# A change to a kernel

A Trainium2 kernel in raw Bass. Each change is traced through the code before it is run; then its result is given, and at the end why.

## The inputs

From the reference program:

~~~python
D_MODEL = 1024
BATCH = 1
SEQ = 256
DEPTH = 2
N_MIXERS = 2
N_POOL_LAYERS = (DEPTH + 1) // 2
N_MOBA_LAYERS = DEPTH // 2
POOL_WINDOWS = (2, 4, 8, 16)
N_POOL_GROUPS = len(POOL_WINDOWS)
POOL_GROUP_DIM = D_MODEL // N_POOL_GROUPS
N_HEADS = 16
HEAD_DIM = D_MODEL // N_HEADS
MOBA_BLOCK = 256
MOBA_TOPK = 3
Q_CHUNK = 32
N_EXPERT_GROUPS = 4
EXPERTS_PER_GROUP = 8
N_EXPERTS = N_EXPERT_GROUPS * EXPERTS_PER_GROUP
EXPERT_TOPK = 2
D_EXPERT = D_MODEL // 4
RMS_EPS = 1e-6
kernel_name = "hybrid_pool_moba_hmoe_adaln"
_drawn_inputs = setup_inputs
def setup_inputs(seed: int = 0) -> dict:
    key = jax.random.key(seed)
    ks = jax.random.split(key, 20)
    D, F, E, G = D_MODEL, D_EXPERT, N_EXPERTS, N_EXPERT_GROUPS
    nrm = lambda k, shape, s: jax.random.normal(k, shape, jnp.float32) * s
    return {
        "x": nrm(ks[0], (BATCH, SEQ, D), 1.0),
        "c": nrm(ks[1], (BATCH, D), 1.0),
        "ada_w": nrm(ks[2], (DEPTH, D, 6 * D), D ** -0.5),
        "ada_b": nrm(ks[3], (DEPTH, 6 * D), 0.02),
        "norm_mix_g": 1.0 + nrm(ks[4], (DEPTH, D), 0.05),
        "norm_ffn_g": 1.0 + nrm(ks[5], (DEPTH, D), 0.05),
        "pool_w": nrm(ks[6], (N_POOL_LAYERS, N_POOL_GROUPS, POOL_GROUP_DIM, POOL_GROUP_DIM), POOL_GROUP_DIM ** -0.5),
        "pool_scale": 1.0 + nrm(ks[7], (N_POOL_LAYERS, D), 0.1),
        "w_qkv": nrm(ks[8], (N_MOBA_LAYERS, D, 3 * D), D ** -0.5),
        "w_o": nrm(ks[9], (N_MOBA_LAYERS, D, D), D ** -0.5),
        "router_group_w": nrm(ks[10], (DEPTH, D, G), D ** -0.5),
        "router_expert_w": nrm(ks[11], (DEPTH, D, E), D ** -0.5),
        "exp_w_gate": nrm(ks[12], (DEPTH, E, D, F), D ** -0.5),
        "exp_w_up": nrm(ks[13], (DEPTH, E, D, F), D ** -0.5),
        "exp_w_down": nrm(ks[14], (DEPTH, E, F, D), F ** -0.5),
        "final_norm_g": 1.0 + nrm(ks[15], (D,), 0.05),
    }
def setup_inputs(seed=0):
    import zlib
    import numpy as np
    out = dict(_drawn_inputs(seed))
    spreads = {}
    factors = {}
    for name, (base, spread) in spreads.items():
        noise = np.random.default_rng([zlib.crc32(name.encode()), seed]).standard_normal(out[name].shape)
        drawn = base * np.exp(spread * noise) if base else spread * noise
        out[name] = __import__('jax').numpy.asarray(drawn.astype(out[name].dtype))
    for name, factor in factors.items():
        out[name] = (out[name] * factor).astype(out[name].dtype)
    return out
~~~

## The kernel

This version passes the check below. Parts that the changes do not touch are left out, as marked.

~~~python
from contextlib import ExitStack
import numpy as np
import concourse.bass as bass
from concourse import mybir
P = 128
SEQ, D, F, E = 256, 1024, 256, 32
NG, EPG, TOPK = 4, 8, 2
NH, DH = 16, 64
T = SEQ // P
KC = D // P
NSLOT = SEQ * TOPK
LIST = P * TOPK
CAP = 32
PAD = NSLOT + CAP
# ... lines 15 to 17 left out
NL = NG + E
# ... lines 19 to 27 left out
BIG = 3.0e38
# ... lines 29 to 31 left out
F32 = mybir.dt.float32
I32 = mybir.dt.int32
AX = mybir.AxisListType.X
# ... lines 35 to 42 left out
    i = e - sum(a < e for a in ALONE[L])
    if L == 0:
        return (0, 2, 3, 1)[i % R], (2, 2, 2, 3)[i % R] + i // R
    return (3, 1, 2, 0)[i % R], (12, 13, 14, 15)[i % R] + i // R
SH_M, SC_M, G_M, SH_F, SC_F, G_F = range(6)
ADA_PART = [[(2, 2 * g, k) for g in range(2) for k in range(KC)]
            + [(1, v, k) for v in (SC_F, G_F) for k in range(0, KC, 2)],
            [(2, 2 * g, k) for g in range(3) for k in range(KC)]]
WIDTHS = (512, 512, 256, 512, 512)
UNIT = {name: i for i, name in enumerate(
    "q0 k0 q1 k1 va0 vb0 q2 k2 q3 k3 va1 vb1 q4 k4 q5 k5 sums va2 vb2"
    " q6 cols k6 q7 k7 va3 bb vb3".split())}
def constants():
    slopes = np.broadcast_to((2.0 ** (-8.0 * np.arange(1, NH + 1) / NH)).astype(np.float32), (P, NH)).copy()
    first8 = np.broadcast_to(np.arange(EPG, 0, -1, dtype=np.float32), (P, EPG)).copy()
    quarter = (np.arange(P) % 32 == 0).astype(np.float32)[:, None]
    one_of4 = (np.arange(P)[:, None] == 32 * np.arange(4)[None, :]).astype(np.float32)
    pull = np.concatenate([np.eye(P // 2, NL), np.eye(P // 2, NL)], 0).astype(np.float32)
    of_eight = np.arange(P)[:, None] // KC == np.arange(P)[None, :] % (P // KC)
    in_eight = np.arange(P)[:, None] % KC == np.arange(KC)[None, :]
# ... lines 63 to 69 stand in the diff
NVEC = 2 * 6 + 5
def by_columns(ada_b, norm_mix_g, norm_ffn_g, pool_scale):
    b = np.asarray(ada_b).reshape(2, 6, D)
    rows = [b[L, v] for L in range(2) for v in range(6)]
    rows += [norm_mix_g[0], norm_mix_g[1], norm_ffn_g[0], norm_ffn_g[1], pool_scale[0]]
    return np.stack([np.asarray(r) for r in rows]).reshape(NVEC, KC, P).transpose(2, 0, 1).reshape(P, -1)
def router_by_blocks(router_group_w, router_expert_w):
    w = np.concatenate([np.asarray(router_group_w), np.asarray(router_expert_w)], 2)
    return w.reshape(2, KC, P, NL).transpose(2, 0, 1, 3).reshape(P, -1)
def gate_bias(ada_b):
    return np.asarray(ada_b).reshape(2, 6, 2, D // 2)[:, G_F].transpose(1, 0, 2)
def program(nc, x, c, ada_w, ada_b, norm_mix_g, norm_ffn_g, pool_w, pool_scale, w_qkv, w_o,
            router_group_w, router_expert_w, exp_w_gate, exp_w_up, exp_w_down, final_norm_g,
            vecs, router, gbias, misc, out):
    ctx = ExitStack()
    with ctx:
        def sb(name, shape, dt=F32):
            return ctx.enter_context(nc.sbuf_tensor(name, shape, dt))
        sems = {}
        def S(*name):
            key = "_".join(map(str, name))
            if key not in sems:
                sems[key] = ctx.enter_context(nc.semaphore(key))
# ... lines 93 to 104 stand in the diff
        of_eight = cst[:, o + NL:o + NL + P].rearrange("p (k r) -> p k r", k=KC)
        in_eight = cst[:, o + NL + P:o + NL + P + KC]
        o += NL + P + KC
        of_expert, of_lane = cst[:, o:o + E], cst[:, o + E:o + 2 * E]
        far_lane, own_tile = cst[:, o + 2 * E:o + 2 * E + 1], cst[:, o + 2 * E + 1:o + 2 * E + 2]
        NE = o + 2 * E + 2
        iota, alibi = cst[:, NE:NE + NSLOT], cst[:, NE + NSLOT:NM]
        ones = sb("ones", [P, P])
        ccol = sb("ccol", [P, KC])
        cact = sb("cact", [P, KC])
        vec = sb("vec", [P, NVEC * KC])
        bias = vec[:, 0:12 * KC].rearrange("p (l v k) -> p l v k", l=2, v=6)
        mix_gain = vec[:, 12 * KC:14 * KC].rearrange("p (l k) -> p l k", l=2)
        ffn_gain = vec[:, 14 * KC:16 * KC].rearrange("p (l k) -> p l k", l=2)
        pool_gain = vec[:, 16 * KC:17 * KC]
        colp = sb("colp", [P, 2, 6, KC])
        colq = sb("colq", [P, 2, 2, KC])
        craw = sb("craw", [P, 6, KC])
        ring = sb("ring", [P, R + 1, SLOT])
        rw = sb("rw", [P, 2, KC, NL])
        bsm = sb("bsm", [P, NL])
        bb = sb("bb", [P, NL])
        used = [0]
        def in_slot(*shape):
            n = int(np.prod(shape))
# ... lines 130 to 139 left out
        shw = in_slot(KC, NL)
        spread = in_slot(2, P)
        keep = sb("keep", [P, 2 * D])
        reg_h = hx[:, 0:T * D]
        reg_a = sb("reg_a", [P, KC * PAD])
        reg_b = sb("reg_b", [P, 2 * KC * SEQ])
        reg_c = sb("reg_c", [P, 14 * P])
# ... lines 147 to 150 left out
        pick = keep[:, 0:NSLOT].rearrange("p (t s) -> p t s", t=T)
        diag = keep[:, NSLOT:NSLOT + T * 4 * P].rearrange("p (t f q) -> p t f q", t=T, f=4)
        band_sb = [reg_a[:, 0:NG * SEQ].rearrange("p (g q) -> p g q", g=NG),
                   reg_a[:, NG * SEQ:NG * (SEQ + P)].rearrange("p (g q) -> p g q", g=NG)]
# ... lines 155 to 170 left out
        ss = sb("ss", [P, T])
        ssp = sb("ssp", [P, 2, T, 2])
        eps = sb("eps", [P, 1])
        spare = sb("spare", [P, 3])
        rt = sb("rt", [P, 5, T])
        rs = sb("rs", [P, 5, T])
        nmx = sb("nmx", [P, 2, 2, T])
        psm = sb("psm", [P, 2, 2, T])
        prc = sb("prc", [P, 2, 2, T])
        xe = sb("xe", [P, 2, KC, T * CAP])
        gb = sb("gb", [2, D // 2])
        sil = reg_c[:, 1024:1280].rearrange("p (b f) -> p b f", b=2)
        he = reg_c[:, 1280:1536].rearrange("p (b f) -> p b f", b=2)
        heT = sb("heT", [P, 2, 2 * T * CAP])
        ye = sb("ye", [P, 2, D // 2])
        Ssb = xe[:, 0, :, :].rearrange("p k c -> p (k c)")[:, 0:SEQ]
        prT = [[buf[:, 3 * P * a:3 * P * (a + 1)] for a in range(2)]
               for buf in (xe[:, :, :, :].rearrange("p b k c -> p (b k c)"), ye[:, :, :].rearrange("p b d -> p (b d)"))]
        taken = [0]
        def scratch(shape):
            n = int(np.prod(shape[1:]))
            ap = ye[0:shape[0], :, :].rearrange("p b d -> p (b d)")[:, taken[0]:taken[0] + n]
            taken[0] += n
            assert taken[0] <= 2 * (D // 2)
            if len(shape) == 3:
                return ap.rearrange("p (a b) -> p a b", a=shape[1])
            return ap.rearrange("p (a b c) -> p a b c", a=shape[1], b=shape[2]) if len(shape) == 4 else ap
        lg = scratch([P, T, NG + E])
        gm = scratch([P, T, 1])
# ... lines 200 to 220 stand in the diff
        off_i = sb("off_i", [1, 2, T * E], I32)
        NV = NQ * T * E
        ov_ind, ov_rank, ov_src, ov_base, ov_expert, ov_tile, ov_one, ov_dump = (
            keep[:, i * NV:(i + 1) * NV] for i in range(8))
        ov_of = sb("ov_of", [P, 8])
        ov_n = sb("ov_n", [1, 2], I32)
        ov_i = sb("ov_i", [1, 2], I32)
        bank = [ctx.enter_context(nc.psum_tensor(f"bank{i}", [P, 512], F32)) for i in range(8)]
        def gate_w(s):
            return ring[:, s, 0:2048].rearrange("p (k f) -> p k f", k=KC)
        def up_w(s):
            return ring[:, s, 2048:4096].rearrange("p (k f) -> p k f", k=KC)
        def down_w(s):
            part = reg_b[:, 0:2048] if s == FREED else ring[:, s, 4096:6144]
            return part.rearrange("p (j d) -> p j d", j=2)
        def gate_up_w(s):
            return hx[:, :] if s == FREED else ring[:, s, 0:4096]
        def cols_w(s, n):
            return ring[:, s, 0:KC * n].rearrange("p (k n) -> p k n", k=KC)
# ... lines 240 to 252 left out
        def full_at(turn):
            return 16 * (turn + 1)
        def wait_item(eng, at):
            s, turn = at
            eng.wait_ge(S("ring_first", s), full_at(turn))
            eng.wait_ge(S("ring_mid", s), full_at(turn))
            eng.wait_ge(S("ring_last", s), full_at(turn))
        def third_full(eng, a, i):
            s, turn = ADA_AT[a]
            eng.wait_ge(S(("ring_first", "ring_mid", "ring_last")[i], s), full_at(turn))
        def beyond(eng, L):
            eng.wait_ge(S("ovf_ready"), L + 1)
            return eng.value_load(ov_n[0:1, L:L + 1], min_val=0, max_val=NQ * T * E)
        def two(b, k):
            return bank[b + k // 2][:, k % 2 * SEQ:(k % 2 + 1) * SEQ]
        by_tile = [(0, 0), (1, 0), (0, 1), (1, 1)]
        by_half = [(0, 0), (0, 1), (1, 0), (1, 1)]
        wo_bank = (0, 7, 2, 4)
        def mixed(L, k):
# ... lines 272 to 277 stand in the diff
                return bank[3][:, 0:2 * KC]
            if n == 4:
                return bank[5][:, 0:2 * KC]
            return bank[7][:, 2 * KC * n:2 * KC * n + WIDTHS[n] // 32]
        bb_at = bank[3][:, 0:NL]
        strided_at = bank[7][:, 64:64 + 2 * KC]
        squares_at = bank[3][:, 64:64 + T]
        ROOTS = (0, 2, 3, 5, 6)
        block = ctx.enter_context(nc.Block())
        @block.sync
        def _(sp):
            def split3(at, dst, src, cuts):
                s, turn = at
                if turn:
                    sp.wait_ge(S("ring_free", s), turn)
                    sp.wait_ge(S("down_free", s), turn)
                for (a, b), name in zip(cuts, ("ring_first", "ring_mid", "ring_last")):
                    sp.dma_start(dst[:, a:b], src[:, a:b]).then_inc(S(name, s), 16)
            def ada_third(a, i):
# ... lines 297 to 330 left out
            def expert_at(L, e):
                s, turn = exp_at(L, e)
                if s == R:
                    sp.wait_ge(S("cols_full"), 3 + 2 * L)
                    sp.wait_ge(S("counts"), L + 1)
# ... lines 336 to 363 left out
            sp.dma_start(cst[:, 2 * P:NE], misc).then_inc(S("misc_loaded"), 16)
# ... lines 365 to 414 left out
            sp.dma_start(gfin, final_norm_g.rearrange("(a d) -> a d", a=1).broadcast_to([P, D]))\
# ... lines 416 to 424 left out
        def _(pool):
            nc.gpsimd.memset(ones[:, :], 1.0).then_inc(S("ones_ready"), 1)
# ... lines 427 to 429 left out
            def then(ins):
                steps[0] += 1
                ins.then_inc(S("pool_step"), 1)
                pool.wait_ge(S("pool_step"), steps[0])
            def where(dst, src, pattern, base, per_row, op, fill):
                return nc.gpsimd.affine_select(dst, src, pattern, op, fill, base=base, channel_multiplier=per_row)
            def ident_and_tri():
                then(nc.gpsimd.memset(cst[:, 0:P], 0.0))
                then(where(ident, ident, [[-1, P]], 0, 1, ALU.not_equal, 1.0))
                where(tri, ones[:, :], [[1, P]], 0, -1, ALU.is_gt, 0.0).then_inc(S("ident_made"), 1)
            def bands():
# ... lines 441 to 443 left out
                then(last)
# ... lines 445 to 447 left out
                then(last)
                for g, w in enumerate(WINDOWS):
                    last = nc.gpsimd.tensor_copy(band_sb[0][:, g, 0:w], count[:, 0:w])
                then(last)
                for b, n in zip(band_sb, (SEQ, P)):
                    last = where(b, b, [[0, NG], [1, n]], 0, -1, ALU.is_ge, 0.0)
                then(last)
                for b, n in zip(band_sb, (SEQ, P)):
                    for g, w in enumerate(WINDOWS):
                        last = where(b[:, g, :], b[:, g, :], [[-1, n]], w - 1, 1, ALU.is_ge, 0.0)
                then(last)
                for i, b in enumerate(band_sb):
                    last = nc.gpsimd.tensor_tensor(b[:, :, 0:P], b[:, :, 0:P], ident.unsqueeze(1).broadcast_to([P, NG, P]),
                                                   ALU.subtract)
                last.then_inc(S("bands_made"), 1)
            def distances():
# ... lines 464 to 466 left out
                then(last)
                for t in range(T):
                    part = alibi[:, t * P:t * P + (t + 1) * P]
                    last = where(part, part, [[-1, (t + 1) * P]], t * P, 1, ALU.is_ge, MASKED)
# ... lines 471 to 474 left out
            nc.gpsimd.iota(iota, [[1, NSLOT]], base=0, channel_multiplier=0, allow_small_or_imprecise_dtypes=True)\
                .then_inc(S("iota_made"), 1)
            distances()
            def pick_tokens(L, e, b, t, k0=0, k1=KC):
                off = pool.value_load(off_i[0:1, L, bass.ds(e + t * E, 1)], min_val=0, max_val=NSLOT)
                nc.gpsimd.tensor_copy(xe[:, b, k0:k1, t * CAP:(t + 1) * CAP], hS[:, k0:k1, bass.ds(off, CAP)])\
                    .then_inc(S("xe_ready", L), 1)
            def overflow(L):
                with pool.Fori(0, beyond(pool, L)) as i:
                    pool.wait_ge(S("ovf_item", L), i + 1)
                    pool.sem_inc(S("ovf_seen"), 1)
                    off = pool.value_load(ov_i[0:1, 0:1], min_val=0, max_val=NSLOT)
# ... lines 487 to 490 left out
            for L in range(2):
                pool.wait_ge(S("off_ready"), L + 1)
# ... lines 493 to 512 left out
        def _(pe):
            def mm(o_, l_, r_, start, stop):
                return nc.tensor.matmul(o_, l_, r_, start=start, stop=stop)
            def waited():
                nc.tensor.nop(nofuse=True)
            def third(a, i, n):
# ... lines 519 to 522 left out
                dst = bank[sums_bank[n]]
# ... lines 524 to 526 left out
                for u in range(3 - vectors):
                    for q in range(4):
                        k = r + u
                        last = mm(dst[32 * q:32 * q + 32, 0:WIDTHS[n]], cact[:, k:k + 1].broadcast_to([P, 32]),
# ... lines 531 to 537 left out
            def gate_third(a, i):
# ... lines 539 to 544 left out
                for u in range(2):
                    for g in range(4):
                        last = mm(bank[4][32 * g:32 * g + 32, :], cact[:, r + u:r + u + 1].broadcast_to([P, 32]),
# ... lines 548 to 552 left out
            def gate_sums():
                pe.wait_ge(S("acc_step"), 4 * KC)
                for g in range(4):
                    c = D + g // T * 512
                    mm(bank[4][32 * g:32 * g + 32, :], ones[:, 0:32], acc[:, 1, c:c + 512], True, False)
            def gate_bias_rows(L):
                pe.wait_ge(S("gb_loaded"), 16 * (L + 1))
                for g in range(4):
                    last = mm(bank[4][32 * g:32 * g + 32, :], ident[0:2, g // T:g // T + 1].broadcast_to([2, 32]),
                              gb[:, :], False, True)
                last.then_inc(S("gf_full"), 1)
            def columns_of(dst, width):
                for j in range(width // P):
                    last = mm(dst.rearrange("p (q j) -> p j q", q=4)[:, j, :], row[:, j * P:(j + 1) * P], one_of4, True, True)
# ... lines 567 to 570 left out
            def sums_of(dst, g):
                pe.wait_ge(S("acc_step"), 2 * KC * (g + 1))
                for q in range(4):
                    last = mm(dst[32 * q:32 * q + 32, 0:512], ones[:, 0:32], acc[:, g, q * 512:(q + 1) * 512], True, True)
                return last
            def strided(L):
                pe.wait_ge(S("spread_ready"), L + 1)
                for i in range(2):
                    last = mm(strided_at[:, i * KC:(i + 1) * KC], spread[:, i, :], in_eight, True, True)
                last.then_inc(S("strided_full"), 1)
            def keep_busy(n, b):
                for i in range(n):
                    mm(bank[b][:, 0:448], ident, cst[:, 0:448], True, True)
            def band_sum(t, g):
                return mm(bank[6][:, :].rearrange("p (g q) -> p g q", g=2)[:, :, t * P:SEQ], ones[:, :],
                          band_sb[t][:, g:g + 2, :], t == 0, t == T - 1)
            def squares(L, k):
                pe.wait_ge(S("sq_ready"), L * KC + max(k, 3) + 1)
                mm(bank[1][32 * (k % 4):32 * (k % 4) + 32, 0:SEQ], ones[:, 0:32], sqT[:, k, :], k < 4, k >= KC - 4)\
                    .then_inc(S("sums"), 1)
            def logits(L, k):
                return mm(bank[6][64 * (k % 2):64 * (k % 2) + 64, 0:SEQ], rwA[:, k, :], xT[:, k, :], k < 2, k >= KC - 2)
            def square_columns(L):
                pe.wait_ge(S("S_kept"), L + 1)
                pe.wait_ge(S("bb_ready"), 1)
                for t in range(T):
                    last = mm(squares_at[:, t:t + 1], Ssb[:, t * P:(t + 1) * P], quarter, True, True)
                last.then_inc(S("squares_full"), 1)
            def route(L):
                pe.wait_ge(S("L_kept"), L + 1)
                for t in range(T):
                    last = mm(lg_at(t, NL), Lsb[:, t * P:(t + 1) * P], pull, True, True)
                last.then_inc(S("lg_full"), 1)
                if L:
                    square_columns(L)
                for t in range(T):
                    if t:
                        pe.wait_ge(S("rt_ready"), ROOTS[1 + 2 * L] + 1)
                    for k in range(KC):
                        last = nc.tensor.transpose(bank[2 * t + k // 4][:, k % 4 * P:(k % 4 + 1) * P],
                                                   xT[:, k, t * P:(t + 1) * P], ident)
                        if k % 4 == 3:
                            last.then_inc(S("x_back"), 1)
                strided(L)
                if L == 0:
                    gate_third(6, 2)
                    gate_third(7, 0)
# ... lines 618 to 628 stand in the diff
                    gate_bias_rows(0)
                else:
                    pe.wait_ge(S("x_kept"), 4 * L + 4)
                    seed(0, 1)
                    pe.wait_ge(S("gf_ready"), L + 1)
                    seed(0, 0)
                    pe.wait_ge(S("strided_ready"), L + 1)
                    seed(1, 1)
            def seed(half, t):
                return mm(bank[4 + half + 2 * t][:, :], ident, x_sb[:, t, half * 512:half * 512 + 512], True, False)
            def later_seeds(L):
                pe.wait_ge(S("counts_read"), L + 1)
                seed(1, 0).then_inc(S("seeded"), 1)
                if L == 0:
                    pe.wait_ge(S("gf_ready"), L + 1)
                    pe.wait_ge(S("strided_ready"), L + 1)
                    for half, t in ((0, 0), (0, 1), (1, 1)):
                        seed(half, t)
            def gather(L):
                pe.wait_ge(S("xr_ready"), 4 * L + 4)
                pe.wait_ge(S("x_kept"), 4 * L + 4)
                for t in range(T):
                    pe.wait_ge(S("pick_ready"), L * T + t + 1)
                    for k in range(KC):
                        if t:
                            pe.wait_ge(S("hS_ready"), T * KC * L + k // 2 * 2 + 2)
                        mm(two(0, k), h_str[:, t, k, :], pick[:, t, :], True, True).then_inc(S("gathered"), 1)
            def table(L):
                pe.wait_ge(S("diag_ready"), L * T + T)
                for g in range(4):
                    last = mm(bank[3][32 * g:32 * g + 32, :], ones[:, 0:32],
                              diag[:, g % T, :, :].rearrange("p f q -> p (f q)"), True, True)
                last.then_inc(S("tab_full"), 1)
            def hidden(dst, w, b):
                for k in range(KC):
                    for j in range(2):
                        last = mm(dst[j * 64:(j + 1) * 64, :], xe[:, b, k, :], w(k, j), k == 0, k == KC - 1)
                return last
            def turn_he(dst, b):
                for j in range(2):
                    last = mm(dst[j * 64:(j + 1) * 64, 2 * P:3 * P], he[:, b, j * 64:(j + 1) * 64], ident, True, True)
                return last
            def down(dst, wd, b, c0=0, c1=512):
                for j in range(2):
                    for half in range(2):
                        last = mm(dst[half * 64:(half + 1) * 64, c0:c1], heT[:, b, j * 64:(j + 1) * 64],
                                  wd[:, j, half * 512 + c0:half * 512 + c1], j == 0, j == 1)
                return last
            def add_rows(b, c0=0, c1=512, stop=False):
                for g, (half, t) in enumerate(by_half):
                    rows = slice(32 * g, 32 * g + 32)
                    yield mm(bank[4 + half + 2 * t][:, c0:c1], share[rows, b, :], ye[rows, b, c0:c1], False, stop)
# ... lines 681 to 688 left out
            def first_hidden(L):
# ... lines 690 to 695 left out
                for k in range(KC):
                    pe.wait_ge(S("xe_ready", L), 3 + k // 4)
                    for j in range(2):
                        last = mm(bank[0][j * 64:(j + 1) * 64, 0:F], xe[:, 0, k, :], gu[:, k, j, :, :], k == 0, k == KC - 1)
# ... lines 700 to 830 left out
            def pooled(k0, k1):
                for k in range(k0, k1):
                    for t in range(T):
                        last = mm(two(0, k)[:, t * P:SEQ], h[:, t, k * P:(k + 1) * P], band_sb[t][:, k // 2, :],
# ... lines 835 to 843 left out
            keep_busy(1, 5)
# ... lines 845 to 853 left out
            for k in range(KC):
                pe.wait_ge(S("pT_ready"), 2 * (k // 2) + 2)
                for cc in range(2):
                    last = mm(mixed(0, k), pw[:, k // 2 * 2 + cc, k % 2 * P:(k % 2 + 1) * P], pT[:, k // 2 * 2 + cc, :],
# ... lines 858 to 866 left out
            keep_busy(1, 6)
# ... lines 868 to 870 left out
            keep_busy(1, 6)
            third(5, 2, 2)
            keep_busy(1, 6)
# ... lines 874 to 877 left out
            mm(bb_at, ones[:, :], bsm[:, :], True, True).then_inc(S("bb_full"), 1)
            keep_busy(1, 6)
# ... lines 880 to 883 left out
            keep_busy(1, 6)
# ... lines 885 to 931 left out
            def bias_unit():
                pe.wait_ge(S("shw_ready"), 2)
                mm(place("bb")[:, 0:NL], ones[:, :], bsm[:, :], True, True).then_inc(S("unit_full"), 1)
            def head_rows(name, m, which):
                dst = place(f"{name}{m}")
                w = qkv_w(QKV_AT[m // 2][0])
                for k in range(KC):
                    if name == "q" and m == 0:
                        pe.wait_ge(S("hT_dve" if k // 2 % 2 else "hT_act"), (2, 2, 1, 2, 3, 4, 3, 4)[k])
                    last = mm(dst[:, 0:SEQ], w[:, k, which, m % 2 * P:m % 2 * P + P], hT[:, k, :], k == 0, k == KC - 1)
                last.then_inc(S("unit_full"), 1)
            def values(j, t):
                dst = place(("va", "vb")[t] + str(j))
                w = qkv_w(QKV_AT[j][0])
                for k in range(KC):
                    last = mm(dst[:, 0:SEQ], hT[:, k, t * P:(t + 1) * P], w[:, k, 2, :], k == 0, k == KC - 1)
                last.then_inc(S("unit_full"), 1)
            def scores(m):
# ... lines 950 to 952 left out
                for t in range(T):
                    for a in range(2):
                        rows_a = slice(a * DH, (a + 1) * DH)
                        last = mm(bank[1 + 2 * (m % 2) + a][:, t * P:t * P + (t + 1) * P],
# ... lines 957 to 967 left out
            def weigh(m):
# ... lines 969 to 971 left out
                for t in range(T):
                    for a in range(2):
                        last = mm(bk[a * DH:(a + 1) * DH, t * P:SEQ], v[:, t, m * P + a * DH:m * P + (a + 1) * DH],
                                  prT[m % 2][a][:, t * SEQ:t * P + SEQ], t == 0, t == T - 1)
                last.then_inc(S("pv_done"), 1)
            def project(p, m0, m1):
# ... lines 978 to 983 left out
                for k in (2 * p, 2 * p + 1):
                    for m in range(m0, m1):
                        last = mm(mixed(1, k), w[:, m, k % 4 * P:(k % 4 + 1) * P], oT[:, m, :], m == m0, m == m1 - 1)
# ... lines 987 to 1055 left out
            pe.wait_ge(S("s_read"), NH)
# ... lines 1057 to 1084 left out
        def _(act):
# ... lines 1086 to 1114 left out
            def route(L):
                act.wait_ge(S("gd_ready"), L + 1)
                nc.scalar.activation(gd[:, :, :], gd[:, :, :], ACT.Exp).then_inc(S("gexp"), 1)
                act.wait_ge(S("ed_ready"), L + 1)
                nc.scalar.activation(ed[:, :, :], ed[:, :, :], ACT.Exp).then_inc(S("gexp"), 1)
# ... lines 1120 to 1276 left out
            def take_bias():
                copy(bb[:, :], unit("bb")[:, 0:NL]).then_inc(S("unit_read"), 1)
# ... lines 1279 to 1384 left out
        def _(dve):
            steps = [0]
            def then(ins):
                steps[0] += 1
                ins.then_inc(S("dve_step"), 1)
                dve.wait_ge(S("dve_step"), steps[0])
            def tt(o_, a_, b_, op):
                return nc.vector.tensor_tensor(o_, a_, b_, op)
            def stt(o_, a_, s_, b_, op0, op1):
                return nc.vector.scalar_tensor_tensor(o_, a_, s_, b_, op0, op1)
            halves = [0]
            def ada_steps(n):
                for _ in range(n):
# ... lines 1398 to 1401 left out
                    dst, w = acc[:, g, cols], third_w(s, i)[:, cols]
                    if half == 0:
                        third_full(dve, a, i)
                    if r == 0:
                        ins = nc.vector.tensor_scalar(dst, w, cact[:, r:r + 1], None, ALU.mult)
                    else:
                        dve.wait_ge(S("acc_step"), halves[0] - 1)
                        ins = stt(dst, w, cact[:, r:r + 1], dst, ALU.mult, ALU.add)
# ... lines 1410 to 1418 left out
            def column(L, v, src):
                dst = colp[:, L, v, :]
                add_bias = tt(dst, src, bias[:, L, v, :], ALU.add)
                if v in (SC_M, SC_F):
                    then(add_bias)
                    stt(dst, dst, 1.0, (mix_gain if v == SC_M else ffn_gain)[:, L, :], ALU.add, ALU.mult)\
                        .then_inc(S("col_ready", L), 1)
                elif (L, v) == (0, G_M):
                    then(add_bias)
                    tt(dst, dst, pool_gain, ALU.mult).then_inc(S("col_ready", L), 1)
# ... lines 1429 to 1431 left out
            def spread_columns(L):
                if L:
                    dve.wait_ge(S("strided_full"), L)
                for i, v in enumerate((SC_F, SH_F)):
                    last = tt(spread[:, i, :].rearrange("p (k r) -> p k r", k=KC), of_eight,
                              colp[:, L, v, :].unsqueeze(2).broadcast_to([P, KC, P // KC]), ALU.mult)
# ... lines 1438 to 1440 left out
                nc.vector.tensor_copy(colq[:, L, :, :], strided_at.rearrange("p (w k) -> p w k", w=2))\
                    .then_inc(S("strided_ready"), 1)
            def router_shift(L):
                dve.wait_ge(S("rw_loaded"), 16 * (L + 1))
                then(tt(shw[:, :, :], rw[:, L, :, :], colp[:, L, SH_F, :].unsqueeze(2).broadcast_to([P, KC, NL]), ALU.mult))
                nc.vector.tensor_reduce(bsm[:, :], shw[:, :, :].rearrange("p k n -> p n k"), AX, ALU.add)\
                    .then_inc(S("shw_ready"), 1)
            def router_scale(L):
                dve.wait_ge(S("rwA_clear"), L + 1)
                tt(rwA[:, :, 0:NL], rw[:, L, :, :], colp[:, L, SC_F, :].unsqueeze(2).broadcast_to([P, KC, NL]), ALU.mult)\
                    .then_inc(S("rwA_ready"), 1)
            def add_mixed(L, k, late=0):
                dve.wait_ge(S("mix_out", L), 4 * late + k // 2 + 1)
                if late:
                    dve.wait_ge(S("mixed", L), k + 1)
                    if k in (3, 7):
                        dve.sem_inc(S("ring_free", WO_AT[k // 4][0]), 1)
                        dve.sem_inc(S("down_free", WO_AT[k // 4][0]), 1)
                stt(xT[:, k, :], mixed(L, k), colp[:, L, G_M, k:k + 1], xT[:, k, :], ALU.mult, ALU.add)\
# ... lines 1460 to 1472 stand in the diff
                nc.vector.tensor_copy(Lsb, bank[6][:, 0:SEQ]).then_inc(S("L_kept"), 1)
                reciprocal(i, slice(0, T), 1)
                dve.wait_ge(S("rs_ready"), ROOTS[i] + 1)
                if L == 0:
                    dve.wait_ge(S("bb_ready"), 1)
                dve.wait_ge(S("lg_full"), L + 1)
# ... lines 1479 to 1517 stand in the diff
                for t in range(T):
                    line = iota[:, t * LIST:(t + 1) * LIST]
# ... lines 1520 to 1528 stand in the diff
                nc.vector.tensor_reduce(num[:, :, 0:2].rearrange("p t i -> p i t"),
                                        at[:, :, :].rearrange("p i (t n) -> p i t n", t=T), AX, ALU.add)
                dve.wait_ge(S("gexp"), L * 2 + 2)
                then(nc.vector.tensor_reduce(gsum[:, :, :], gd[:, :, :], AX, ALU.add))
                then(nc.vector.tensor_scalar(eden[:, :, :], ed[:, :, :], 1.0, None, ALU.add))
                then(tt(eden[:, :, :], eden[:, :, :], gsum[:, :, :], ALU.mult))
                then(nc.vector.reciprocal(num[:, :, 2:3], eden[:, :, :]))
                then(tt(num[:, :, 3:4], num[:, :, 2:3], ed[:, :, :], ALU.mult))
                for t in range(T):
                    tt(diag[:, t, :, :], ident.unsqueeze(1).broadcast_to([P, 4, P]),
                       num[:, t, :].unsqueeze(2).broadcast_to([P, 4, P]), ALU.mult).then_inc(S("diag_ready"), 1)
                nc.vector.memset(hS[:, :, NSLOT:PAD], 0.0).then_inc(S("hS_pad"), 1)
            def count_beyond(L):
                for q in range(NQ):
                    then(nc.vector.tensor_scalar(ov_ind[:, q * T * E:(q + 1) * T * E], cnt[:, :], float(CAP * (q + 1)), None,
                                                 ALU.is_gt))
                then(nc.vector.tensor_reduce(ov_of[:, 0:1], ov_ind, AX, ALU.add))
                nc.vector.tensor_copy(ov_n[:, L:L + 1], ov_of[0:1, 0:1]).then_inc(S("ovf_ready"), 1)
            def list_beyond(L):
# ... lines 1548 to 1552 left out
                step(nc.vector.tensor_tensor_scan(ov_rank, ones[:, 0:1].broadcast_to([P, NV]), ov_ind, 0.0, ALU.mult, ALU.add))
                step(tt(ov_rank, ov_rank, ov_ind, ALU.subtract))
                for q in range(NQ):
                    part = slice(q * T * E, (q + 1) * T * E)
                    step(nc.vector.tensor_scalar(ov_src[:, part], offc[:, :], float(CAP * q + CAP), None, ALU.add))
                    for t in range(T):
                        half = slice(q * T * E + t * E, q * T * E + (t + 1) * E)
                        step(nc.vector.tensor_scalar(ov_base[:, half], of_expert, float(CAP * q + CAP), None, ALU.add))
                        step(nc.vector.tensor_scalar(ov_expert[:, half], of_expert, 1.0 / RANKS, None, ALU.mult))
# ... lines 1562 to 1564 left out
            def gate_he(L, e, b):
                dve.wait_ge(S("gu_ready", L), e + 1)
                dve.wait_ge(S("sil_ready", L), e + 1)
                tt(he[:, b, :], sil[:, b, :], bank[b][:, P:2 * P], ALU.mult).then_inc(S("he_ready", L), 1)
# ... lines 1569 to 1571 left out
            def match(L, e, first=False):
                if not first:
                    dve.wait_ge(S("share_ready", L), e)
                stt(hit, tab[:, 0:2 * P], of_lane[:, bass.ds(e, 1)], tab[:, 2 * P:4 * P], ALU.is_equal, ALU.mult)\
                    .then_inc(S("matched", L), 1)
            def match_rows(L, e, b):
                dve.wait_ge(S("matched", L), e + 1)
                tt(share[:, b, :], hit[:, 0:P], hit[:, P:2 * P], ALU.add).then_inc(S("share_ready", L), 1)
            def gated(dst, src, c0=0, c1=512):
                return tt(dst, src, gfb[:, c0:c1], ALU.mult)
# ... lines 1582 to 1616 left out
            def overflow(L, listed):
                with dve.Fori(0, beyond(dve, L)) as i:
# ... lines 1619 to 1623 left out
                    step(stt(ov_one, ov_rank, ov_of[:, 4:5], ov_ind, ALU.is_equal, ALU.mult))
                    for n, of in enumerate((ov_src, ov_expert, ov_base, ov_tile)):
                        step(nc.vector.tensor_tensor_reduce(ov_dump, ov_one, of, 1.0, 0.0, ALU.mult, ALU.add,
                                                            ov_of[:, n:n + 1]))
                    step(nc.vector.tensor_scalar(ov_of[:, 4:5], ov_of[:, 4:5], 1.0, None, ALU.add))
                    nc.vector.tensor_copy(ov_i[:, :], ov_of[0:1, 0:2]).then_inc(S("ovf_item", L), 1)
                    step(nc.vector.tensor_scalar(ov_of[:, 5:6], own_tile, ov_of[:, 3:4], FAR, ALU.is_equal, ALU.mult))
                    step(stt(ov_of[:, 6:7], far_lane, ov_of[:, 2:3], ov_of[:, 5:6], ALU.add, ALU.add))
                    step(stt(hit, tab[:, 0:2 * P], ov_of[:, 6:7], tab[:, 2 * P:4 * P], ALU.is_equal, ALU.mult))
                    step(tt(share[:, 0, :], hit[:, 0:P], hit[:, P:2 * P], ALU.add))
                    dve.wait_ge(S("sil_ready", L), i + (E + 1))
                    tt(he[:, 0, :], sil[:, 0, :], bank[0][:, P:2 * P], ALU.mult).then_inc(S("he_ready", L), 1)
# ... lines 1636 to 1660 left out
            def tile_sum(L, t):
                dve.wait_ge(S("ssp_ready"), 4 * L + 2 * t + 2)
                tt(ss[:, t:t + 1], ssp[:, L, t, 0:1], ssp[:, L, t, 1:2], ALU.add).then_inc(S("ss_ready"), 1)
# ... lines 1664 to 1675 left out
            for k in range(KC):
                dve.wait_ge(S("pT_full"), k // 2 + 1)
                dve.wait_ge(S("shb_ready"), k + 1)
                stt(pT[:, k, :], two(0, k), colp[:, 0, SC_M, k:k + 1], shb[:, k, :], ALU.mult, ALU.add)\
# ... lines 1680 to 1704 left out
            def scaled_half(t):
                nc.vector.tensor_scalar(h[:, t, 512:D], bank[5 + 2 * t][:, :], rs[:, 2, t:t + 1], None, ALU.mult)\
# ... lines 1707 to 1724 left out
            for k in (2, 3, 6, 7):
                dve.wait_ge(S("hT_full"), k // 2 + 1)
                nc.vector.tensor_scalar(hT[:, k, :], two(4, k), colp[:, 1, SC_M, k:k + 1], colp[:, 1, SH_M, k:k + 1],
                                        ALU.mult, ALU.add).then_inc(S("hT_dve"), 1)
            def front(m):
# ... lines 1730 to 1732 left out
                for a in range(2):
                    hd = 2 * m + a
                    dve.wait_ge(S("s_full"), hd + 1)
                    stt(sc[m % 2][a], alibi, slopes[:, hd:hd + 1], bank[1 + 2 * (m % 2) + a][:, 0:3 * P],
                        ALU.mult, ALU.add).then_inc(S("s_read"), 1)
                    dve.wait_ge(S("s_read"), hd + 1)
                    for t in range(T):
                        nc.vector.tensor_reduce(nmx[:, m % 2, a, t:t + 1], sc[m % 2][a][:, t * P:t * P + (t + 1) * P],
                                                AX, ALU.max, negate=True).then_inc(S("mx_ready"), 1)
            def back(m):
                for a in range(2):
                    dve.wait_ge(S("exp_done"), 4 * m + 2 * a + 2)
                    then(nc.vector.reciprocal(prc[:, m % 2, a, :], psm[:, m % 2, a, :]))
                    for t in range(T):
                        p = sc[m % 2][a][:, t * P:t * P + (t + 1) * P]
                        nc.vector.tensor_scalar(p, p, prc[:, m % 2, a, t:t + 1], None, ALU.mult)\
# ... lines 1749 to 1805 left out
            for t in range(T):
                dve.wait_ge(S("ssp_ready"), 4 + by_half.index((0, t)) + 1)
                nc.vector.tensor_scalar(ss[:, t:t + 1], ssp[:, 1, t, 0:1], 1.0 / D, EPS, ALU.mult, ALU.add)\
                    .then_inc(S("ss_ready"), 1)
                tt(result[:, t, 0:512], bank[4 + 2 * t][:, :], gfin[:, 0:512], ALU.mult).then_inc(S("gained"), 1)
            for t in range(T):
                reciprocal(4, slice(t, t + 1), t + 1)
                dve.wait_ge(S("rs_ready"), ROOTS[4] + t + 1)
                stt(result[:, t, 512:D], bank[5 + 2 * t][:, :], rs[:, 4, t:t + 1], gfin[:, 512:D], ALU.mult, ALU.mult)\
# ... lines 1815 to 1817 left out
def kernel(**inputs):
# ... lines 1819 to 1827 left out
    for name, a in [(n, inputs[n]) for n in _INS] + list(laid.items()) + list(constants().items()):
        a = _np.ascontiguousarray(a)
        arrays[f"in_{name}_dram"] = a
        args[name] = nc.dram_tensor(f"in_{name}_dram", a.shape, _mybir.dt.from_np(a.dtype), kind="ExternalInput").ap()
    out = nc.dram_tensor("out_0_dram", (1, SEQ, D), _mybir.dt.float32, kind="ExternalOutput").ap()
# ... lines 1833 to 1835 left out
~~~

## The check

Each version is built for the chip and then run in the instruction-level simulator with its race detector on. The run must end, and the outputs must be finite and agree with the reference within bounds. A version can fail by a data race, a semaphore race, a deadlock, NaN or inf, wrong values, a read of memory that it has not written, or a refusal by the build. The simulator fills memory that was never written with NaN and refuses most reads of bytes that still belong to an earlier tile. The race detector takes semaphore waits and drains, with what follows from them, as order. Queue order serves between TensorE's matmuls and transposes, except in the row-tile case below; on another engine it does not order a compute instruction's write after an earlier compute instruction's read, whatever the distance. It also counts as data races, when nothing orders them, two engines on one PSUM bank and 32-partition quadrant, reads included; two matmuls from different row tiles of one tiling mode into one bank and quadrant; and two Pool instructions in which different Q7 cores both read or both write the same 16 partitions, the cores being counted from each operand's start partition. A wait on an engine's compute instruction covers its earlier compute instructions. Most reads of SBUF or PSUM bytes last written under another tensor's name are refused, padding included.

## Change 1, to the kernel above

~~~diff
--- before.py
+++ after.py
@@ -63,7 +63,8 @@
     of_expert = np.broadcast_to(RANKS * np.arange(E, dtype=np.float32), (P, E))
     lane = (np.arange(P) % CAP).astype(np.float32)[:, None]
     tile = (np.arange(P) // CAP % T).astype(np.float32)[:, None]
-    misc = np.concatenate([slopes, first8, quarter, one_of4, pull,
+    first32 = np.broadcast_to(np.arange(E, 0, -1, dtype=np.float32) / (2 * E), (P, E))
+    misc = np.concatenate([slopes, first8, first32, quarter, one_of4, pull,
                            of_eight.astype(np.float32), in_eight.astype(np.float32),
                            of_expert, of_expert + lane, lane - FAR, tile], 1)
     return {"misc": np.ascontiguousarray(misc)}
@@ -93,12 +94,13 @@
             return sems[key]
         hx = sb("hx", [P, 2 * T * D])
         x_sb = hx[:, T * D:2 * T * D].rearrange("p (t d) -> p t d", t=T)
-        NM = 2 * P + NSLOT + 3 * P + NH + EPG + 1 + 4 + NL + P + KC + 2 * E + 2
+        NM = 2 * P + NSLOT + 3 * P + NH + EPG + E + 1 + 4 + NL + P + KC + 2 * E + 2
         cst = sb("cst", [P, NM])
         ident, tri = cst[:, 0:P], cst[:, P:2 * P]
         o = 2 * P
         slopes, first8 = cst[:, o:o + NH], cst[:, o + NH:o + NH + EPG]
-        o += NH + EPG
+        first32 = cst[:, o + NH + EPG:o + NH + EPG + E]
+        o += NH + EPG + E
         quarter, one_of4 = cst[:, o:o + 1], cst[:, o + 1:o + 5]
         o += 5
         pull = cst[:, o:o + NL]
@@ -200,21 +202,20 @@
         gd = scratch([P, T, NG])
         gsum = scratch([P, T, 1])
         geq = scratch([P, T, NG])
-        goh = scratch([P, T, NG])
-        prod = scratch([P, T, NG, EPG])
-        se = [scratch([P, T, EPG]) for i in range(2)]
-        emx = [scratch([P, T, 1]) for i in range(2)]
-        eeq = scratch([P, T, EPG])
+        pen = scratch([P, T, NG])
         ecm = scratch([P, T, 1])
-        eoh = [scratch([P, T, EPG]) for i in range(2)]
-        both = scratch([P, T, EPG])
+        among = scratch([P, T, E])
+        key = scratch([P, T, E])
+        best = scratch([P, T, EPG])
+        keys = scratch([P, T, EPG])
         ed = scratch([P, T, 1])
         eden = scratch([P, T, 1])
         msk = scratch([P, 2, T, E])
         mask = scratch([P, T, E])
-        counted = sb("counted", [P, 3, T * E])
-        cnt, endc, offc = (counted[:, i, :] for i in range(3))
+        counted = sb("counted", [P, 2, T * E])
+        cnt, offc = (counted[:, i, :] for i in range(2))
         posn = scratch([P, T * E])
+        ahead = scratch([P, T * E])
         at = scratch([P, 2, T * E])
         slot_of = scratch([P, 2, T])
         num = scratch([P, T, 4])
@@ -272,6 +273,7 @@
             return two(0, k) if L == 0 else bank[wo_bank[k // 2]][:, k % 2 * SEQ:(k % 2 + 1) * SEQ]
         def lg_at(t, n):
             return bank[5][:, 384 + t * 64:384 + t * 64 + n]
+        count_at, rank_at, place_at, offset_at = (bank[5][:, i * T * E:(i + 1) * T * E] for i in range(4))
         sums_bank = (4, 5, 4, 2, 6)
         def cols_at(n):
             if n == 3:
@@ -618,11 +620,14 @@
                 else:
                     gate_sums()
                     gate_bias_rows(1)
-                    keep_busy(3, 6)
-                pe.wait_ge(S("mask_ready"), L + 1)
-                mm(bank[5][:, 0:T * E], ones[:, :], mask[:, :, :].rearrange("p t n -> p (t n)"), True, True)
-                mm(bank[5][:, T * E:2 * T * E], tri, mask[:, :, :].rearrange("p t n -> p (t n)"), True, True)\
-                    .then_inc(S("counts"), 1)
+                pe.wait_ge(S("mask_ready"), 2 * L + 1)
+                by_expert = mask[:, :, :].rearrange("p t n -> p (t n)")
+                mm(place_at, tri, by_expert, True, False)
+                pe.wait_ge(S("mask_ready"), 2 * L + 2)
+                mm(place_at, ones[:, :], ahead, False, True).then_inc(S("placed"), 1)
+                mm(rank_at, tri, by_expert, True, True)
+                mm(count_at, ones[:, :], by_expert, True, True)
+                mm(offset_at, ones[:, :], ahead, True, True).then_inc(S("counts"), 1)
                 if L == 0:
                     gate_third(7, 1)
                     gate_third(7, 2)
@@ -1460,13 +1465,6 @@
                     .then_inc(S("mixed", L), 1)
             def wide(ap, n):
                 return ap.broadcast_to([P, T, n])
-            def first_max(val, mx, n, oh, eq, cm):
-                then(nc.vector.tensor_reduce(mx, val, AX, ALU.max))
-                for t in range(T):
-                    last = stt(eq[:, t, :], val[:, t, :], mx[:, t, :], first8[:, EPG - n:EPG], ALU.is_equal, ALU.mult)
-                then(last)
-                then(nc.vector.tensor_reduce(cm, eq, AX, ALU.max))
-                then(tt(oh, eq, wide(cm, n), ALU.is_equal))
             def route(L):
                 i = 1 + 2 * L
                 dve.wait_ge(S("logits"), KC * (L + 1))
@@ -1479,39 +1477,50 @@
                 for t in range(T):
                     last = stt(lg[:, t, :], lg_at(t, NL), rs[:, i, t:t + 1], bb[:, :], ALU.mult, ALU.add)
                 then(last)
-                first_max(lg[:, :, 0:NG], gm[:, :, :], NG, goh[:, :, :], geq[:, :, :], ecm[:, :, :])
-                el = lg[:, :, NG:NG + E].rearrange("p t (g j) -> p t g j", g=NG)
-                for t in range(T):
-                    last = tt(prod[:, t, :, :], el[:, t, :, :],
-                              goh[:, t, :].unsqueeze(2).broadcast_to([P, NG, EPG]), ALU.mult)
+                then(nc.vector.tensor_reduce(gm[:, :, :], lg[:, :, 0:NG], AX, ALU.max))
+                for t in range(T):
+                    last = stt(geq[:, t, :], lg[:, t, 0:NG], gm[:, t, :], first8[:, EPG - NG:EPG], ALU.is_equal, ALU.mult)
                 then(last)
-                then(nc.vector.tensor_reduce(se[0][:, :, :], prod[:, :, :, :].rearrange("p t g j -> p t j g"), AX, ALU.add))
-                first_max(se[0][:, :, :], emx[0][:, :, :], EPG, eoh[0][:, :, :], eeq[:, :, :], ecm[:, :, :])
-                then(stt(se[1][:, :, :], eoh[0][:, :, :], -BIG, se[0][:, :, :], ALU.mult, ALU.add))
-                first_max(se[1][:, :, :], emx[1][:, :, :], EPG, eoh[1][:, :, :], eeq[:, :, :], ecm[:, :, :])
-                def one_of32(dst, t, of8):
-                    return tt(dst[:, t, :].rearrange("p (g j) -> p g j", g=NG),
-                              goh[:, t, :].unsqueeze(2).broadcast_to([P, NG, EPG]),
-                              of8[:, t, :].unsqueeze(1).broadcast_to([P, NG, EPG]), ALU.mult)
-                then(tt(both[:, :, :], eoh[0][:, :, :], eoh[1][:, :, :], ALU.add))
-                for t in range(T):
-                    last = one_of32(mask, t, both)
+                then(nc.vector.tensor_reduce(ecm[:, :, :], geq[:, :, :], AX, ALU.max))
+                for t in range(T):
+                    last = nc.vector.tensor_scalar(pen[:, t, :], geq[:, t, :], ecm[:, t, :], -BIG, ALU.is_lt, ALU.mult)
+                then(last)
+                for t in range(T):
+                    last = tt(among[:, t, :].rearrange("p (g j) -> p g j", g=NG),
+                              lg[:, t, NG:NG + E].rearrange("p (g j) -> p g j", g=NG),
+                              pen[:, t, :].unsqueeze(2).broadcast_to([P, NG, EPG]), ALU.add)
+                then(last)
+                for t in range(T):
+                    last = nc.vector.max(best[:, t, :], among[:, t, :])
+                then(last)
+                for t in range(T):
+                    last = stt(key[:, t, :], among[:, t, :], best[:, t, 1:2], first32, ALU.is_ge, ALU.mult)
+                then(last)
+                for t in range(T):
+                    last = stt(key[:, t, :], among[:, t, :], best[:, t, 1:2], key[:, t, :], ALU.is_gt, ALU.add)
+                then(last)
+                for t in range(T):
+                    last = nc.vector.max(keys[:, t, :], key[:, t, :])
+                then(last)
+                for t in range(T):
+                    last = nc.vector.tensor_scalar(mask[:, t, :], key[:, t, :], keys[:, t, 1:2], None, ALU.is_ge)
                 last.then_inc(S("mask_ready"), 1)
+                dve.wait_ge(S("mask_ready"), 2 * L + 1)
+                by_expert = mask[:, :, :].rearrange("p t n -> p (t n)")
+                nc.vector.memset(ahead[:, 0:1], 0.0)
+                nc.vector.tensor_tensor_scan(ahead[:, 1:T * E], ones[:, 0:T * E - 1], by_expert[:, 0:T * E - 1], 0.0,
+                                             ALU.mult, ALU.add).then_inc(S("mask_ready"), 1)
                 tt(gd[:, :, :], lg[:, :, 0:NG], wide(gm[:, :, :], NG), ALU.subtract).then_inc(S("gd_ready"), 1)
-                tt(ed[:, :, :], emx[1][:, :, :], emx[0][:, :, :], ALU.subtract).then_inc(S("ed_ready"), 1)
+                tt(ed[:, :, :], best[:, :, 1:2], best[:, :, 0:1], ALU.subtract).then_inc(S("ed_ready"), 1)
                 for i in range(2):
                     for t in range(T):
-                        last = one_of32(msk[:, i, :, :], t, eoh[i])
+                        last = nc.vector.tensor_scalar(msk[:, i, t, :], key[:, t, :], keys[:, t, i:i + 1], None, ALU.is_equal)
                 then(last)
                 strided_columns(L)
-                ranks = bank[5][:, T * E:2 * T * E]
                 both_at = at[:, :, :]
                 both_msk = msk[:, :, :, :].rearrange("p i t n -> p i (t n)")
-                dve.wait_ge(S("counts"), L + 1)
-                then(nc.vector.tensor_tensor_scan(endc[:, :], ones[:, 0:T * E], bank[5][:, 0:T * E], 0.0, ALU.mult, ALU.add))
-                then(tt(offc[:, :], endc[:, :], bank[5][:, 0:T * E], ALU.subtract))
-                then(tt(posn[:, :], ranks, offc[:, :], ALU.add))
-                then(tt(both_at, both_msk, posn[:, :].unsqueeze(1).broadcast_to([P, 2, T * E]), ALU.mult))
+                dve.wait_ge(S("placed"), L + 1)
+                then(tt(both_at, both_msk, place_at.unsqueeze(1).broadcast_to([P, 2, T * E]), ALU.mult))
                 then(nc.vector.tensor_reduce(slot_of[:, :, :], at[:, :, :].rearrange("p i (t n) -> p i t n", t=T), AX, ALU.add))
                 dve.wait_ge(S("x_back"), 4 * L + 4)
                 dve.wait_ge(S("iota_made"), 1)
@@ -1520,9 +1529,11 @@
                     then(nc.vector.tensor_scalar(pick[:, t, :], line, slot_of[:, 0, t:t + 1], None, ALU.is_equal))
                     stt(pick[:, t, :], line, slot_of[:, 1, t:t + 1], pick[:, t, :], ALU.is_equal, ALU.add)\
                         .then_inc(S("pick_ready"), 1)
-                nc.vector.tensor_copy(off_i[:, L, :], offc[0:1, :]).then_inc(S("off_ready"), 1)
-                nc.vector.tensor_copy(cnt[:, :], bank[5][:, 0:T * E])
-                then(tt(posn[:, :].rearrange("p (t n) -> p t n", t=T), ranks.rearrange("p (t n) -> p t n", t=T),
+                dve.wait_ge(S("counts"), L + 1)
+                nc.vector.tensor_copy(off_i[:, L, :], offset_at[0:1, :]).then_inc(S("off_ready"), 1)
+                nc.vector.tensor_copy(offc[:, :], offset_at)
+                nc.vector.tensor_copy(cnt[:, :], count_at)
+                then(tt(posn[:, :].rearrange("p (t n) -> p t n", t=T), rank_at.rearrange("p (t n) -> p t n", t=T),
                         of_expert.unsqueeze(1).broadcast_to([P, T, E]), ALU.add))
                 dve.sem_inc(S("counts_read"), 1)
                 then(tt(both_at, both_msk, posn[:, :].unsqueeze(1).broadcast_to([P, 2, T * E]), ALU.mult))
~~~

### Trace

1. The diff, hunk by hunk.
   - `misc` gains `first32` [P, 32].
   - `NM` grows by E, and the slice offset `o` moves by E.
   - Scratch in `ye` swaps `goh, prod, se, emx, eeq, eoh, both` for `pen, among, key, best, keys, ahead`. `counted` drops from 3 rows to 2, losing `endc`.
   - `count_at, rank_at, place_at, offset_at` are four 64-column ranges of `bank[5]`.
   - PE `route`: `keep_busy(3, 6)` goes. `mask_ready` now counts 2 per layer. There are five matmuls into bank 5, with increments on `placed` and `counts`.
   - DVE: `first_max` goes, and selection is done by `nc.vector.max` and keys.
   - DVE: `ahead` is a scan in SBUF. `place_at` is read after `placed`, and the other three ranges after `counts`.

2. Constants. Is the layout of `misc` the same on both sides? The concatenation is slopes 16, first8 8, first32 32, quarter 1, one_of4 4, pull. The slices take `o..o+16`, `o+16..o+24` and `o+24..o+56`, then `o += NH + EPG + E` for `quarter`. `NE` derives from `o`, so the load `cst[:, 2 * P:NE]` follows, and `NM` gained the same 32. This closes.

3. Scratch. With T=2 the visible tiles are:
   - lg 72, gm 2, gd 8, gsum 2, geq 8, pen 8, ecm 2: 102
   - among 64, key 64, best 16, keys 16: 262
   - ed 2, eden 2, msk 128, mask 64: 458
   - posn 64, ahead 64, at 128, slot_of 4, num 8: 726

   The assert allows 1024. The local `key` inside `S` is that function's own variable, so the scratch named `key` does not disturb it.

4. Selection values. `geq` is 4..1 on maximal groups and 0 elsewhere, and `ecm` is its maximum. `pen` is 0 for the chosen group and -3e38 for the rest, so `among` stays finite.
   `best` takes eight values from 32. The first `key` pass gives 32/64 down to 1/64 on entries at least the second value. The second pass adds 1 to entries strictly above it. With distinct values the winner's key exceeds 1 and the runner-up's is at most 0.5, so `keys[0]` and `keys[1]` name them. With a tie at the second value, the lower index has the larger key. With a tied top pair both keys lie at or below 0.5 and the lower index still comes first.
   `mask` is key >= `keys[1]`, which is two entries. `ed` is best[1] - best[0], as before. Each dependent step is closed by `then(last)`, whose wait covers both t instructions.

5. `ahead`. The memset writes column 0 and the scan writes columns 1 to 63, which do not overlap. The scan's increment makes `mask_ready` 2L+2, and a wait on it covers the earlier memset. The scan reads `mask` after `dve.wait_ge(S("mask_ready"), 2 * L + 1)`.
   For L=0 the values go 1, 2; for L=1 they go 3, 4. PE waits for 1 then 2, and for 3 then 4, so each wait has one meeting increment in the printed code.
   Exclusive prefix sums per partition, summed over partitions by `ones`, give the offset. Column 0 gives 0, and column 63 gives the total of the earlier columns. So offset = sum of `ahead`, and place = tri part + offset, matching the old `ranks + offc`.

6. Accumulation in bank 5. `mm(place_at, tri, by_expert, True, False)` clears the bits of the bank and sets columns 128 to 191. Before the second matmul, `mm(place_at, ones[:, :], ahead, False, True)`, no other matmul targets bank 5, since PE only waits there. The bits are therefore set and the second adds. The later `start=True` matmuls clear bits but not data, as the Trainium skill's PSUM page states, so the placed values survive. Columns 0 to 255 do not overlap `lg_at` at 384 to 511.

7. Who else touches bank 5 while these matmuls run? The PE queue from the second `place_at` matmul on is:
   - `mm(place_at, ones[:, :], ahead, False, True).then_inc(S("placed"), 1)`
   - `mm(rank_at, tri, by_expert, True, True)`
   - `mm(count_at, ones[:, :], by_expert, True, True)`
   - `mm(offset_at, ones[:, :], ahead, True, True).then_inc(S("counts"), 1)`

   No wait stands between the `placed` increment and the last three.
   On DVE, `dve.wait_ge(S("placed"), L + 1)` is followed at once by `tt(both_at, both_msk, place_at.unsqueeze(1)..., ALU.mult)`, which reads `bank[5][:, 128:192]` on all 128 partitions.
   For L=0, `placed` reaches 1 when the second matmul ends. DVE may then read columns 128 to 191 while PE writes columns 64 to 127, 0 to 63 and 192 to 255 of the same 2 KiB bank, in all four quadrants.

8. Could another wait order them? DVE must not read until `offset_at` is done, or PE must hold until DVE has read.
   - `dve.wait_ge(S("counts"), L + 1)` stands only after the `pick` loop, behind the read.
   - Before the read, `strided_columns(L)` depends on work from `strided(L)`, which PE issues before the mask wait, so it says nothing of these later matmuls. Part of its body is left out, but its purpose is `strided_at` in bank 7.
   - `x_back` also comes from earlier transposes, and its wait is after the read.
   - In the other direction, PE waits for nothing from DVE between `placed` and `counts`.

   So the pair is unordered. The Trainium skill's PSUM page says TensorE writing and VectorE reading one bank × quadrant collide even at disjoint columns, and that guarding must be by bank. The check counts exactly this pair as a data race. The removed code waited for `counts`, placed on the last of its two matmuls, before any DVE read of the bank.

9. Remaining places. `off_i`, `offc`, `cnt` and `posn` read bank 5 after `counts`. The `then` on `posn` covers the preceding copies, so `counts_read` and the bank 5 seed `seed(1, 0)` are ordered. Earlier DVE reads of `lg_at` end before `mask_ready`, so the first `place_at` matmul is safe. `overflow` still reads `offc` and `cnt` from `counted`, and both are written before use.

10. Weighing. Arithmetic, space and semaphore counts hold. The fault is the DVE read of `place_at` in bank 5, left unordered with the PE matmuls into `rank_at`, `count_at` and `offset_at`. It needs no particular schedule for a detector that works from waits, and it is met in the first `route(0)`. The forecast is a data race, as a PSUM bank conflict.

Verdict before the run: it fails with a data race (chance of passing: 5 in 100).

### Result

The version failed with a data race.

~~~text
PsumBankConflict: PSUM bank conflict (core 0): DVE READ(bank5) and the earlier PE WRITE(bank5) both use PSUM bank 5, partitions 0-31, and nothing orders them: the earlier instruction is PE instruction #224 and engine DVE is only synchronized with PE instructions through #221.
Prior Instruction I-1255 :  PE Matmult out=[dt.float32@bank5_set+192:[[512, 128], [1, 64]]] in=[dt.float32@ye_set+522:[[1024, 128], [1, 64]], dt.float32@ones_set:[[128, 128], [1, 128]]] start_tensor_calc=True stop_tensor_calc=True tile_size=(128, 128) tile_position=(0, 0)  update:S[counts]++1
Current Instruction I-5004 : DVE TensorTensor wait:S[placed]>=1 out=[dt.float32@ye_set+586:[[1024, 128], [1, 128]]] in=[dt.float32@ye_set+266:[[1024, 128], [1, 128]], dt.float32@bank5_set+128:[[512, 128], [0, 2], [1, 64]]] op=AluOpType.mult  update:S[dve_step]++1
~~~

## Trying a fix

Steps 7 and 8 found this. The DVE read `bank5_set+128`, released by `placed` (PE #221), meets PE #224, the `offset_at` write at `bank5_set+192`. DVE needs #224 complete before its first read; waiting on `counts` supplies that and keeps the fused placement.

~~~diff
--- before.py
+++ after.py
@@ -625,5 +625,5 @@
                 mm(place_at, tri, by_expert, True, False)
                 pe.wait_ge(S("mask_ready"), 2 * L + 2)
-                mm(place_at, ones[:, :], ahead, False, True).then_inc(S("placed"), 1)
+                mm(place_at, ones[:, :], ahead, False, True)
                 mm(rank_at, tri, by_expert, True, True)
                 mm(count_at, ones[:, :], by_expert, True, True)
@@ -1520,5 +1520,5 @@
                 both_at = at[:, :, :]
                 both_msk = msk[:, :, :, :].rearrange("p i t n -> p i (t n)")
-                dve.wait_ge(S("placed"), L + 1)
+                dve.wait_ge(S("counts"), L + 1)
                 then(tt(both_at, both_msk, place_at.unsqueeze(1).broadcast_to([P, 2, T * E]), ALU.mult))
                 then(nc.vector.tensor_reduce(slot_of[:, :, :], at[:, :, :].rearrange("p i (t n) -> p i t n", t=T), AX, ALU.add))
@@ -1530,5 +1530,4 @@
                     stt(pick[:, t, :], line, slot_of[:, 1, t:t + 1], pick[:, t, :], ALU.is_equal, ALU.add)\
                         .then_inc(S("pick_ready"), 1)
-                dve.wait_ge(S("counts"), L + 1)
                 nc.vector.tensor_copy(off_i[:, L, :], offset_at[0:1, :]).then_inc(S("off_ready"), 1)
                 nc.vector.tensor_copy(offc[:, :], offset_at)
~~~

`counts` rides on the last of the five matmuls, so all are complete before any DVE read of their results. They need only the two `mask_ready` increments, already issued by then, so no cycle of waits arises. `counts` still rises once per layer, and the later reads stay behind the moved wait. The remaining risk is a fault in the new selection or in the reuse of `ye` that the conflict hid; the printed lines show none. Chance of passing: 88 in 100.

The patched version passed the check.

The run confirms that waiting for `counts` before `place_at` is read closes the conflict; the patched version was not run on a chip. The patch cures the fault and gives up the overlap of that read with the last three matmuls. Dropping `placed` and the later wait was not tested alone. The forecast's "need only the two `mask_ready` increments" is false: PE first passes other waits, such as `pe.wait_ge(S("spread_ready"), L + 1)`.

## Why change 1 failed

The deciding rule, in the check and on the Trainium skill's PSUM page, goes by bank and 32-partition quadrant, not by column. Before the change, `counts` sat on the last matmul of its group and DVE waited for it before reading the results.

The page says a TensorE write and a VectorE read overlapping in one bank and quadrant raise `PSUM_COLLISION`, and the read mostly returns wrong data. A run on a chip would be spoiled in this way whenever the two overlap; how often they would here was not measured.

The trace in hindsight. The trace's forecast was right, and by the true cause. Step 7 decided it and step 8 shut the alternatives.

Step 8 has one false claim: the removed code waited for `counts` "before any DVE read of the bank". DVE's `stt(lg[:, t, :], lg_at(t, NL), ...)` reads `bank[5]` from column 384 earlier, after `lg_full`. The true statement covers only reads of the count and rank columns.

Step 9 names the wrong reader: in the printed lines `cnt` is read by `count_beyond` and `offc` by `list_beyond`, not by `overflow`. The conclusion that both are written before use is untouched.

Step 4 says that each dependent step is closed by `then(last)`. The `mask` step is closed by `last.then_inc(S("mask_ready"), 1)` and `dve.wait_ge(S("mask_ready"), 2 * L + 1)` instead, which order it just as well.

Step 8 rested partly on left-out lines of `strided_columns`; the message settles that no hidden wait ordered the pair.

To carry over. When a semaphore on an earlier matmul lets another engine access PSUM sooner, check whether matmuls behind it write the same PSUM bank and quadrant, even at other columns, with nothing to order them against that access.
